# A change to a kernel

A Trainium2 kernel in Tile. Each change is traced through the code before it is run; then its result is given, and at the end why.

## The inputs

From the reference program:

~~~python
D_MODEL = 1024
BATCH = 1
SEQ = 256
DEPTH = 2
GRID_W = 64
CTX_LEN = 256
HEAD_DIM = 64
NA_HEADS = 6
NA_WIN_R = 8
NA_WIN_C = 16
RET_HEADS = 6
RET_CHUNK = 128
POOL_WINDOWS = (2, 4, 8, 16)
POOL_GROUP = 64
NA_WIDTH = NA_HEADS * HEAD_DIM
RET_WIDTH = RET_HEADS * HEAD_DIM
POOL_WIDTH = POOL_GROUP * len(POOL_WINDOWS)
D_MIX = NA_WIDTH + RET_WIDTH + POOL_WIDTH
O_NA_Q = 0
O_NA_K = O_NA_Q + NA_WIDTH
O_NA_V = O_NA_K + NA_WIDTH
O_RET_Q = O_NA_V + NA_WIDTH
O_RET_K = O_RET_Q + RET_WIDTH
O_RET_V = O_RET_K + RET_WIDTH
O_RET_G = O_RET_V + RET_WIDTH
O_POOL = O_RET_G + RET_WIDTH
D_PROJ = O_POOL + POOL_WIDTH
ROPE_BASE = 10000.0
ROPE_PAIRS = HEAD_DIM // 4
PEER_HEADS = 8
PEER_NKEYS = 128
PEER_KEY_DIM = 128
PEER_TOPK = 16
PEER_BLOCK = 128
N_EXPERTS = PEER_NKEYS * PEER_NKEYS
NORM_EPS = 1e-6
NEG_INF = -1e30
kernel_name = 'hybrid_na_retention_pool_peer_dit'
_drawn_inputs = setup_inputs
def setup_inputs(seed: int = 0) -> dict:
    key = jax.random.key(seed)
    ks = jax.random.split(key, 21)
    f32 = jnp.float32
    def nrm(k, shape, scale):
        return jax.random.normal(k, shape, f32) * scale
    base_logit = jnp.log(2.0 ** (5.0 + jnp.arange(RET_HEADS, dtype=f32)) - 1.0)
    return {
        'x': nrm(ks[0], (BATCH, SEQ, D_MODEL), 1.0),
        'c': nrm(ks[1], (BATCH, D_MODEL), 1.0),
        'ctx': nrm(ks[2], (BATCH, CTX_LEN, D_MODEL), 1.0),
        'c_ctx': nrm(ks[3], (D_MODEL,), 1.0),
        'norm1_w': 1.0 + nrm(ks[4], (DEPTH, D_MODEL), 0.02),
        'norm2_w': 1.0 + nrm(ks[5], (DEPTH, D_MODEL), 0.02),
        'w_ada': nrm(ks[6], (DEPTH, D_MODEL, 6 * D_MODEL), 0.5 * D_MODEL ** -0.5),
        'b_ada': nrm(ks[7], (DEPTH, 6 * D_MODEL), 0.01),
        'w_in': nrm(ks[8], (DEPTH, D_MODEL, D_PROJ), D_MODEL ** -0.5),
        'w_out': nrm(ks[9], (DEPTH, D_MIX, D_MODEL), D_MIX ** -0.5),
        'na_rpb': nrm(ks[10], (DEPTH, NA_HEADS, 2 * NA_WIN_R - 1, 2 * NA_WIN_C - 1), 0.02),
        'ret_decay_fwd': base_logit + nrm(ks[11], (DEPTH, RET_HEADS), 0.01),
        'ret_decay_bwd': base_logit + nrm(ks[12], (DEPTH, RET_HEADS), 0.01),
        'ret_gn_w': 1.0 + nrm(ks[13], (DEPTH, RET_WIDTH), 0.02),
        'pool_w': nrm(ks[14], (DEPTH, len(POOL_WINDOWS), POOL_GROUP, POOL_GROUP), POOL_GROUP ** -0.5),
        'pool_scale': 1.0 + nrm(ks[15], (DEPTH, POOL_WIDTH), 0.02),
        'peer_wq': nrm(ks[16], (DEPTH, D_MODEL, PEER_HEADS * 2 * PEER_KEY_DIM), D_MODEL ** -0.5),
        'peer_keys': nrm(ks[17], (DEPTH, 2, PEER_HEADS, PEER_NKEYS, PEER_KEY_DIM), PEER_KEY_DIM ** -0.5),
        'peer_u': nrm(ks[18], (DEPTH, N_EXPERTS, D_MODEL), D_MODEL ** -0.5),
        'peer_v': nrm(ks[19], (DEPTH, N_EXPERTS, D_MODEL), 0.5),
        'final_norm_w': 1.0 + nrm(ks[20], (D_MODEL,), 0.02),
    }
def setup_inputs(seed=0):
    import zlib
    import numpy as np
    out = dict(_drawn_inputs(seed))
    spreads = {}
    factors = {'norm1_w': 4.308,
     'norm2_w': 23.266,
     'b_ada': 2.804,
     'na_rpb': 64.0,
     'ret_gn_w': 7.173,
     'pool_scale': 6.969,
     'final_norm_w': 8.335}
    for name, (base, spread) in spreads.items():
        noise = np.random.default_rng([zlib.crc32(name.encode()), seed]).standard_normal(out[name].shape)
        drawn = base * np.exp(spread * noise) if base else spread * noise
        out[name] = jnp.asarray(drawn.astype(out[name].dtype))
    for name, factor in factors.items():
        out[name] = (out[name] * factor).astype(out[name].dtype)
    return out
~~~

## The kernel

This version passes the check below. Parts that the changes do not touch are left out, as marked.

~~~python
from contextlib import ExitStack, contextmanager
import numpy as np
import concourse.bass as bass
import concourse.tile as tile
from concourse import mybir
from concourse.masks import make_identity
from concourse._compat import with_exitstack
F32 = mybir.dt.float32
F32R = mybir.dt.float32r
BF = mybir.dt.bfloat16
I32 = mybir.dt.int32
U32 = mybir.dt.uint32
AF = mybir.ActivationFunctionType
OP = mybir.AluOpType
AX = mybir.AxisListType
PS = bass.MemoryType.PSUM
DR = bass.MemoryType.DRAM
P = 128
D = 1024
KD = D // P
T = 256
NB = T // P
DEPTH = 2
NH = 6
HD = 64
W6 = NH * HD
# ... lines 27 to 31 left out
QSCALE = HD ** -0.5
class Stream:
    pass
@with_exitstack
def trunk(ctx, tc, A, dbg=None):
    nc = tc.nc
    V, S, G, PE = nc.vector, nc.scalar, nc.gpsimd, nc.tensor
    cst = ctx.enter_context(tc.tile_pool(name="cst", bufs=1))
    per = ctx.enter_context(tc.tile_pool(name="per", bufs=1))
# ... lines 41 to 46 stand in the diff
            for n, (bufs, sp) in kw.items():
                if sp is None:
                    setattr(Q, n, st.enter_context(tc.tile_pool(name=n, bufs=bufs)))
                else:
# ... lines 51 to 57 stand in the diff
        return Q.wk.tile([P, D], F32, name="big", bufs=2)
    def ps_tile():
        return Q.pa.tile([P, 512], F32, name="a")
    def pj_tile():
        return Q.pj.tile([P, 512], F32, name="j")
    ident = cst.tile([P, P], F32, name="ident")
    make_identity(nc, ident)
    ones = cst.tile([P, 1], F32, name="ones")
    G.memset(ones, 1.0)
    iota16 = cst.tile([P, 16], F32, name="iota16")
    nc.sync.dma_start(iota16, A["iota16"])
    rope = cst.tile([P, NB, 64], F32, name="rope")
    nc.sync.dma_start(rope, A["rope"])
    dtab = cst.tile([P, 384], F32, name="dtab")
    nc.sync.dma_start(dtab, A["dtab"])
    etab = cst.tile([P, 4, NB], F32, name="etab")
    nc.sync.dma_start(etab, A["etab"])
    nbias = [cst.tile([P, 512], F32, name=f"nbias{i}") for i in range(2)]
    for t in nbias:
        G.memset(t[:, 256:], 0.0)
    nbi = [0]
    w2T = cst.tile([P, DEPTH, KD], F32, name="w2T")
    nc.sync.dma_start(w2T, A["norm2_wT"])
    iota128 = cst.tile([P, P], F32, name="iota128")
    nc.sync.dma_start(iota128, A["iota128"])
    w1T = cst.tile([P, DEPTH, KD], F32, name="w1T")
    nc.sync.dma_start(w1T, A["norm1_wT"])
    lgx = cst.tile([P, DEPTH, 12], F32, name="lgx")
    nc.sync.dma_start(lgx, A["decay"])
    psc = cst.tile([P, DEPTH, 2], F32, name="psc")
# ... lines 88 to 97 left out
        V.tensor_scalar(ti, v.bitcast(I32), 1, None, op0=OP.logical_shift_right)
        V.tensor_scalar(r.bitcast(I32), ti, -1, 0x5F3759DF, op0=OP.mult, op1=OP.add)
        for _ in range(iters):
# ... lines 101 to 110 left out
    S.activation(ce, ccl, AF.Exp, scale=-1.0)
    V.tensor_scalar(ce, ce, 1.0, None, op0=OP.add)
# ... lines 113 to 117 left out
    V.tensor_scalar(la, lgx, -1.0, None, op0=OP.mult)
    V.tensor_tensor(out=la, in0=la, in1=lgx, op=OP.min)
    S.activation(la, la, AF.Exp)
    V.tensor_scalar(lb, la, 2.0, None, op0=OP.add)
# ... lines 122 to 124 left out
    V.tensor_scalar(lg, lb, 1.0 / 19, 1.0 / 17, op0=OP.mult, op1=OP.add)
# ... lines 126 to 129 left out
    V.tensor_scalar(lb, lgx, 0.0, None, op0=OP.min)
    V.scalar_tensor_tensor(lg, lg, -2.0, lb, op0=OP.mult, op1=OP.add)
    nlg = cst.tile([P, DEPTH, 12], F32, name="nlg")
    V.tensor_scalar(nlg, lg, -1.0, None, op0=OP.mult)
    class Lay:
        pass
    def lay(l):
        L = Lay()
        L.l = l
        L.md = [dr.tile([P, 512], F32, name=f"mods{l}{g}") for g in range(3)]
# ... lines 140 to 146 stand in the diff
                c0 = g * 2048 + h * 1024
                nc.sync.dma_start(w.rearrange("p a b -> p (a b)"), A["w_ada"][L.l, k * P:(k + 1) * P, c0:c0 + 1024])
# ... lines 149 to 154 stand in the diff
        V.tensor_add(m, ps, bt)
        nc.sync.dma_start(L.md[g], m)
        pt = ps_tile()
        for q in range(4):
            PE.transpose(pt[:, q * P:(q + 1) * P], m[:, q * P:(q + 1) * P], ident)
        mv = L.modT[g].rearrange("p r (j q) -> p q j r", j=4)
        for q in range(4):
            V.tensor_copy(mv[:, q], pt[:, q * P:(q + 1) * P].rearrange("p (j z) -> p j z", z=32)[:, :, 0:2])
    def modv(L, vec, r):
        return L.modT[vec // 2][:, r, 8 * (vec % 2):8 * (vec % 2) + 8]
    def bcast_vec(L, vec, r, h, t=None):
        j = (vec % 2) * 2 + h
        t = t2k() if t is None else t
        nc.sync.dma_start(t, L.md[vec // 2][32 * j + r:32 * j + r + 1, :].partition_broadcast(P))
        return t
    def bcast_row(ap):
        t = t2k()
        nc.sync.dma_start(t, ap.partition_broadcast(P))
        return t
    def rms(blocks):
        n = len(blocks)
        ss = sm.tile([P, n], F32, name="ss", tag=f"ss{n}")
        for i, b in enumerate(blocks):
            jk = big()
            S.activation(jk, X[b], AF.Square, accum_out=ss[:, i:i + 1])
        V.tensor_scalar(ss, ss, 1.0 / D, EPS, op0=OP.mult, op1=OP.add)
        return rsqrt(ss, n)
    def put_pair(pair, idx, src):
        hi, lo = pair[0][idx], pair[1][idx]
        S.activation(hi, src, AF.Copy)
        V.tensor_sub(lo, src, hi)
    def norm_T(blocks, pair, mod, L, wT, sc_vec, sh_vec):
# ... lines 187 to 193 left out
        for b0 in blocks[::2]:
            rs = rms([b0, b0 + 1])
            for b in (b0, b0 + 1):
# ... lines 197 to 199 left out
                for q in range(2):
# ... lines 201 to 205 left out
                    for i in range(4):
                        k = q * 4 + i
                        if i % 2:
                            S.activation(t[:, i * P:(i + 1) * P], ps[:, i * P:(i + 1) * P], AF.Identity,
                                         scale=a_ap[:, k:k + 1], bias=b_ap[:, k:k + 1])
# ... lines 211 to 215 left out
    def dec_head(l, h):
        t = Q.fe.tile([P, 384], F32, name="dect", bufs=1)
# ... lines 218 to 221 left out
        S.activation(t, t, AF.Exp)
        V.scalar_tensor_tensor(u, dtab, 0.0, t, op0=OP.is_equal, op1=OP.mult)
        V.tensor_add(t, t, u)
        return t
    def exp_table(l):
        ex = per.tile([P, 2, NB, 12], F32, name="exps")
        for z in range(2):
            for b in range(NB):
                for d_ in range(2):
                    V.tensor_scalar(ex[:, z, b, 6 * d_:6 * d_ + 6], lg[:, l, 6 * d_:6 * d_ + 6],
                                    etab[:, 2 * z + d_, b:b + 1], None, op0=OP.mult)
        S.activation(ex, ex, AF.Exp)
        return ex
    wn = [0]
    def wload(src_ap, n):
        for q in range(4):
            w = Q.wp.tile([P, 2, 512], F32, name="wr", bufs=3)
            nc.sync.dma_start(w[:, :, :n], src_ap[q * 256:(q + 1) * 256, :].rearrange("(k p) c -> p k c", p=P))
            hi = Q.wp.tile([P, 2, 512], F32R, name="whi", bufs=2)
            lo = Q.wp.tile([P, 2, 512], F32R, name="wlo", bufs=2)
            S.activation(hi[:, :, :n], w[:, :, :n], AF.Copy)
            wn[0] += 1
            (G if wn[0] % 4 == 0 else V).tensor_tensor(out=lo[:, :, :n], in0=w[:, :, :n], in1=hi[:, :, :n], op=OP.subtract)
            for k in range(2):
                yield 2 * q + k, hi[:, k, :n], lo[:, k, :n]
    def copy_T(src_list):
        ps = ps_tile()
        n = len(src_list)
        for i, a in enumerate(src_list):
            PE.transpose(ps[:, i * P:(i + 1) * P], a, ident)
        return ps[:, :n * P].rearrange("p (a t) -> p a t", t=P)
    bg = []
    def pump(n=1):
        while bg and n:
            try:
                next(bg[0])
                n -= 1
            except StopIteration:
                bg.pop(0)
    def drain():
        while bg:
            pump(1)
    def proj(src_ap, n, pair, blocks, pm=0):
        hh, hl = pair
        pss = {b: pj_tile() for b in blocks}
        for k, wh, wl in wload(src_ap, n):
            for b in blocks:
                c = slice(b * P, (b + 1) * P)
                PE.matmul(pss[b][:, :n], hh[:, k, c], wh, start=(k == 0), stop=False)
                PE.matmul(pss[b][:, :n], hh[:, k, c], wl, start=False, stop=False)
                PE.matmul(pss[b][:, :n], hl[:, k, c], wh, start=False, stop=(k == KD - 1))
            if k % 2:
                pump(pm)
        return pss
    def proj_T(src_ap, n, pair, t0, N, pm=0):
        hh, hl = pair
        m = n // P
        pss = [pj_tile() for _ in range(m)]
        for k, wh, wl in wload(src_ap, n):
            for i in range(m):
                c = slice(i * P, (i + 1) * P)
                PE.matmul(pss[i][:, :N], wh[:, c], hh[:, k, t0:t0 + N], start=(k == 0), stop=False)
                PE.matmul(pss[i][:, :N], wh[:, c], hl[:, k, t0:t0 + N], start=False, stop=False)
                PE.matmul(pss[i][:, :N], wl[:, c], hh[:, k, t0:t0 + N], start=False, stop=(k == KD - 1))
            if k % 2:
                pump(pm)
        return pss
    def rope_apply(o, ps, b):
        tmp = Q.fe.tile([P, W6], F32, name="ge", bufs=2)
        S.activation(tmp, ps, AF.Copy)
        pv = tmp.rearrange("p (h f u z) -> p h f u z", f=2, u=2, z=16)
        ov = o.rearrange("p (h f u z) -> p h f u z", f=2, u=2, z=16)
        for f in range(2):
            cb = rope[:, b, 16 * f:16 * f + 16].unsqueeze(1).to_broadcast([P, NH, 16])
            sb = rope[:, b, 32 + 16 * f:48 + 16 * f].unsqueeze(1).to_broadcast([P, NH, 16])
            x1, x2 = pv[:, :, f, 0], pv[:, :, f, 1]
            t = t1k()[:, :].rearrange("p (a h z) -> p a h z", a=2, z=16) if False else \
                Q.fe.tile([P, 4, NH, 16], F32, name="rt", bufs=1)
            V.tensor_mul(t[:, 0], x1, cb)
            G.tensor_tensor(out=t[:, 1], in0=x2, in1=sb, op=OP.mult)
            V.tensor_mul(t[:, 2], x1, sb)
            G.tensor_tensor(out=t[:, 3], in0=x2, in1=cb, op=OP.mult)
            V.tensor_sub(ov[:, :, f, 0], t[:, 0], t[:, 1])
            V.tensor_add(ov[:, :, f, 1], t[:, 2], t[:, 3])
    ALL, XB = [0, 1, 2, 3], [2, 3]
    def attention(l, F, b):
        r = 1 if b < 2 else 0
        nk = 2 if r else 4
        kb = [b // 2 * 2, b // 2 * 2 + 1, 0, 1]
        rsum = sm.tile([P, NH], F32, name="rsum")
        po = ps_tile()
        for h in range(NH):
            pr, p0 = h // 2, 64 * (h % 2)
            ps = ps_tile()
            q = F.qT[p0:p0 + 64, pr, b * P:(b + 1) * P]
            mx = sm.tile([P, 1], F32, name="mx")
            pt_ = t2k()
            kx = (b // 2) * T
            PE.matmul(ps[:, 0:256], q, F.kT[p0:p0 + 64, pr, kx:kx + T], start=True, stop=True)
            if not r:
                nb_t = nbias[nbi[0] % 2]
                nbi[0] += 1
                nc.sync.dma_start(nb_t[:, :256], A["na_bias"][l, h, (b % 2) * P:(b % 2) * P + P, :])
                PE.matmul(ps[:, 256:512], q, F.kT[p0:p0 + 64, pr, 0:T], start=True, stop=True)
                sc_ = t2k()
                V.tensor_tensor_reduce(out=sc_, in0=ps, in1=nb_t, scale=1.0, scalar=-3.0e38,
                                       op0=OP.add, op1=OP.max, accum_out=mx)
                V.tensor_scalar(mx, mx, -1.0, None, op0=OP.mult)
                S.activation(pt_, sc_, AF.Exp, bias=mx, accum_out=rsum[:, h:h + 1])
            else:
# ... lines 332 to 338 stand in the diff
                          F.vna[:, kb[i], h * HD:(h + 1) * HD], start=(i == 0), stop=(i == nk - 1))
            yield
        V.reciprocal(rsum, rsum)
# ... lines 342 to 349 stand in the diff
        t0 = b0 * P
        y = Q.fe.tile([P, NB, NH, HD], F32, name="rety", bufs=1)
        if r == 0:
            for b in range(NB):
                for pr in range(3):
                    pc = ps_tile()
                    PE.matmul(pc[:, :256], F.rT[:, pr, t0 + b * P:t0 + (b + 1) * P], F.R[:, pr].rearrange("p h e -> p (h e)"),
                              start=True, stop=True)
                    cr = Q.fe.tile([P, 2, 2, HD], F32, name="t1k", bufs=4)
                    for d_ in range(2):
                        V.tensor_mul(cr[:, d_],
                                     pc[:, :256].rearrange("p (h d e) -> p h d e", h=2, d=2)[:, :, d_],
                                     L.ex[:, 0, b, 6 * d_ + 2 * pr:6 * d_ + 2 * pr + 2].unsqueeze(2).to_broadcast([P, 2, HD]))
                    G.tensor_tensor(out=y[:, b, 2 * pr:2 * pr + 2], in0=cr[:, 0], in1=cr[:, 1], op=OP.add)
                yield
        pin = ps_tile()
        pin2 = ps_tile()
        pin = [pin, pin2]
        for h in range(NH):
            pr, p0 = h // 2, 64 * (h % 2)
            dect = dec_head(l, h)
            ps = ps_tile()
# ... lines 372 to 378 stand in the diff
            for b in range(NB):
                for m in range(NB):
                    PE.matmul(pin[b][:, h * HD:(h + 1) * HD], sd[:, m, b * P:(b + 1) * P],
                              F.rv[:, b0 + m, h * HD:(h + 1) * HD], start=(m == 0), stop=(m == NB - 1))
            yield
        for b in range(NB):
            pv = pin[b][:, :W6].rearrange("p (h d) -> p h d", d=HD)
            if r == 0:
                V.tensor_add(y[:, b], pv, y[:, b])
            else:
                V.tensor_copy(y[:, b], pv)
        yf = y.rearrange("p b h d -> p (b h) d")
        mu = sm.tile([P, NB * NH], F32, name="mu")
        var = sm.tile([P, NB * NH], F32, name="var")
        V.tensor_reduce(out=mu, in_=yf, op=OP.add, axis=AX.X)
        V.tensor_scalar(mu, mu, 1.0 / HD, None, op0=OP.mult)
        V.tensor_sub(yf, yf, mu.unsqueeze(2).to_broadcast([P, NB * NH, HD]))
        sq = big()
        sqv = sq[:, :NB * W6].rearrange("p (a d) -> p a d", d=HD)
        S.activation(sqv, yf, AF.Square)
        V.tensor_reduce(out=var, in_=sqv, op=OP.add, axis=AX.X)
        V.tensor_scalar(var, var, 1.0 / HD, EPS, op0=OP.mult, op1=OP.add)
        rs = rsqrt(var, NB * NH)
        V.tensor_mul(yf, yf, rs.unsqueeze(2).to_broadcast([P, NB * NH, HD]))
# ... lines 403 to 410 stand in the diff
        pwt = Q.fe.tile([P, 2, P], F32, name="t1k", bufs=4)
        nc.sync.dma_start(pwt, A["pool_bd"][l])
        for pr in range(2):
            mt = big().rearrange("p (b g t) -> p b g t", b=NB, g=2)
            nc.sync.dma_start(mt, A["pool_mt"][:, :, 2 * pr:2 * pr + 2, :])
            ps = ps_tile()
            for b in range(NB):
                PE.matmul(ps, pls[b][:, pr * P:(pr + 1) * P], mt[:, b].rearrange("p a t -> p (a t)"),
                          start=(b == 0), stop=(b == NB - 1))
            dT = t1k()
            for hh in range(2):
# ... lines 422 to 430 stand in the diff
        qb = XB if last else ALL
        q0, qn = (T, T) if last else (0, 2 * T)
        F = Stream()
# ... lines 434 to 440 stand in the diff
        F.rT = Q.fe.tile([P, 6, 512], F32, name="rT")
        F.rv = Q.fe.tile([P, 4, W6], F32, name="rv")
        F.sg = Q.fe.tile([P, 4, W6], F32, name="sg")
        F.R = Q.fe.tile([P, 3, 2, P], F32, name="Rst")
        G.memset(F.R, 0.0)
        pss = proj_T(wi[:, 384:768], 384, hT, 0, 512)
        for i in range(3):
            S.activation(F.kT[:, i, :], pss[i], AF.Copy)
        pss = proj(wi[:, 768:1152], 384, hT, ALL)
        for b in ALL:
            S.activation(F.vna[:, b], pss[b][:, :W6], AF.Copy)
# ... lines 452 to 457 stand in the diff
        for b in ALL:
            S.activation(F.rv[:, b], pss[b][:, :W6], AF.Copy)
        rks = []
        pss = proj(wi[:, 1536:1920], 384, hT, ALL, 1)
        for b in ALL:
            o = Q.wk.tile([P, W6], F32, name="rq", bufs=3)
            if b >= 2:
                rope_apply(o, pss[b][:, :W6], b - 2)
            else:
                S.activation(o, pss[b][:, :W6], AF.Copy)
            if b < 2:
                rks.append(o)
            if b in qb:
                S.activation(F.rT[:, 3:6, b * P:(b + 1) * P], copy_T([o[:, i * P:(i + 1) * P] for i in range(3)]),
                             AF.Copy, scale=QSCALE)
            if b == 1:
                for pr in range(3):
                    ps = ps_tile()
                    for c in range(NB):
                        vw = Q.fe.tile([P, 2, 2, HD], F32, name="t1k", bufs=4)
                        for hh in range(2):
                            h = 2 * pr + hh
                            for d_ in range(2):
                                V.tensor_scalar(vw[:, hh, d_], F.rv[:, c, h * HD:(h + 1) * HD],
                                                L.ex[:, 1, c, 6 * d_ + h:6 * d_ + h + 1], None, op0=OP.mult)
                        PE.matmul(ps[:, :256], rks[c][:, pr * P:(pr + 1) * P], vw.rearrange("p a b c -> p (a b c)"),
                                  start=(c == 0), stop=(c == NB - 1))
                    for hh in range(2):
                        S.activation(F.R[hh * 64:(hh + 1) * 64, pr, hh, :],
                                     ps[hh * 64:(hh + 1) * 64, hh * P:(hh + 1) * P], AF.Copy, scale=QSCALE)
        pss = proj(wi[:, 1152:1536], 384, hT, qb, 1)
        for b in qb:
            o = Q.wk.tile([P, W6], F32, name="rq", bufs=3)
            if b >= 2:
                rope_apply(o, pss[b][:, :W6], b - 2)
            else:
                S.activation(o, pss[b][:, :W6], AF.Copy)
            V.tensor_copy(F.rT[:, 0:3, b * P:(b + 1) * P], copy_T([o[:, i * P:(i + 1) * P] for i in range(3)]))
        pss = proj(wi[:, 2304:2688], 384, hT, qb, 1)
        gnw = Q.fe.tile([P, W6], F32, name="ge", bufs=2)
        nc.sync.dma_start(gnw, A["ret_gn_w"][l:l + 1, :].partition_broadcast(P))
        for b in qb:
            e = Q.fe.tile([P, W6], F32, name="ge", bufs=2)
            S.activation(e, pss[b][:, :W6], AF.Exp, scale=-1.0)
            V.tensor_scalar(e, e, 1.0, None, op0=OP.add)
            V.reciprocal(e, e)
            V.tensor_mul(e, e, pss[b][:, :W6])
            G.tensor_tensor(out=F.sg[:, b], in0=e, in1=gnw, op=OP.mult)
        rets = [retention(l, F, L, r) for r in ((0,) if last else (1, 0))]
        for g_ in rets:
            bg.insert(0, g_)
            break
        bg.extend(rets[1:])
        pss = proj(wi[:, 2688:2944], 256, hT, qb, 2)
        pls = {}
        for b in qb:
            o = Q.fe.tile([P, 4 * HD], F32, name="pl", bufs=4)
            S.activation(o, pss[b][:, :256], AF.Copy)
# ... lines 516 to 532 stand in the diff
        V.max_index(out=i16[:, 0:8], in_max=v16[:, 0:8], in_values=vals)
        V.match_replace(out=w[:, :n], in_to_replace=v16[:, 0:8], in_values=vals, imm_value=-3.0e38)
        V.max(out=v16[:, 8:16], in_=w[:, :n])
        V.max_index(out=i16[:, 8:16], in_max=v16[:, 8:16], in_values=w[:, :n])
    def route(v16, i16, pk):
        va = v16.rearrange("p (h t) k -> p h t k", t=2)
        cand_ = big()
        cand = cand_[:, :PH * NC112].rearrange("p (h c) -> p h c", c=NC112)
        V.tensor_tensor(out=cand[:, :, 0:64].rearrange("p h (i j) -> p h i j", j=16),
                        in0=va[:, :, 0, 0:4].unsqueeze(3).to_broadcast([P, PH, 4, 16]),
                        in1=va[:, :, 1, :].unsqueeze(2).to_broadcast([P, PH, 4, 16]), op=OP.add)
        V.tensor_tensor(out=cand[:, :, 64:112].rearrange("p h (i j) -> p h i j", j=4),
                        in0=va[:, :, 0, 4:16].unsqueeze(3).to_broadcast([P, PH, 12, 4]),
                        in1=va[:, :, 1, 0:4].unsqueeze(2).to_broadcast([P, PH, 12, 4]), op=OP.add)
        c16 = Q.fe.tile([P, PH, TK], F32, name="c16", bufs=1)
        ci = Q.fe.tile([P, PH, TK], U32, name="ci", bufs=1)
        for h in range(PH):
            top16(cand[:, h, :], c16[:, h, :], ci[:, h, :], NC112)
        e = Q.fe.tile([P, PH, TK], F32, name="gexp", bufs=1)
        V.tensor_tensor(out=e, in0=c16, in1=c16[:, :, 0:1].to_broadcast([P, PH, TK]), op=OP.subtract)
        S.activation(e, e, AF.Exp)
        gs = sm.tile([P, PH], F32, name="gs")
        V.tensor_reduce(out=gs, in_=e, op=OP.add, axis=AX.X)
        V.reciprocal(gs, gs)
        gate = Q.fe.tile([P, PH, TK], F32, name="gate", bufs=1)
        V.tensor_tensor(out=gate, in0=e, in1=gs.unsqueeze(2).to_broadcast([P, PH, TK]), op=OP.mult)
        ii = [Q.fe.tile([P, PH, TK], I32, name=f"ii{z}", bufs=1) for z in range(4)]
        ci_ = ci.bitcast(I32)
        V.tensor_scalar(ii[0], ci_, 4, None, op0=OP.logical_shift_right)
        V.tensor_scalar(ii[1], ci_, 2, None, op0=OP.logical_shift_right)
        V.tensor_scalar(ii[2], ci_, 3, None, op0=OP.bitwise_and)
        V.tensor_scalar(ii[3], ci_, 12, None, op0=OP.bitwise_and)
        sel_i = Q.fe.tile([P, PH, TK], F32, name="sel_i", bufs=1)
        sel_j = Q.fe.tile([P, PH, TK], F32, name="sel_j", bufs=1)
        V.scalar_tensor_tensor(sel_i, ii[1], -12.0, ii[0], op0=OP.add, op1=OP.max)
        V.scalar_tensor_tensor(sel_j, ci_, 64.0, ii[3], op0=OP.is_lt, op1=OP.mult)
        V.tensor_tensor(out=sel_j, in0=sel_j, in1=ii[2], op=OP.add)
        ib16 = Q.fe.tile([P, 16, 16], BF, name="ib16", bufs=1)
        V.tensor_copy(ib16, i16)
        iv = ib16.rearrange("p (h t) k -> p h t k", t=2)
        idf = []
        for z, sl in ((0, sel_i), (1, sel_j)):
            eq_ = big()
            eq = eq_.bitcast(BF).rearrange("p (h k z) -> p h k z", k=TK, z=16)
            V.tensor_tensor(out=eq, in0=sl.unsqueeze(3).to_broadcast([P, PH, TK, 16]),
                            in1=iota16.unsqueeze(1).unsqueeze(1).to_broadcast([P, PH, TK, 16]), op=OP.is_equal)
            V.tensor_tensor(out=eq, in0=eq, in1=iv[:, :, z, :].unsqueeze(2).to_broadcast([P, PH, TK, 16]), op=OP.mult)
            o = Q.fe.tile([P, PH, TK], F32, name=f"id{z}", bufs=1)
            V.tensor_reduce(out=o, in_=eq, op=OP.add, axis=AX.X)
            idf.append(o)
        flat = lambda t: t.rearrange("p h k -> p (h k)")
        flat = lambda t: t.rearrange("p h k -> p (h k)")
# ... lines 585 to 597 stand in the diff
            nc.sync.dma_start(kT[:, :n], A["keysT"][l, :, s0:s0 + n, :])
            pss = proj_T(A["peer_wq"][l, :, s0 * P:(s0 + n) * P], n * P, h2, t0, N)
            qT = Q.fe.tile([P, 3, 512], F32, name="qrT", bufs=2)
            for i in range(n):
                S.activation(qT[:, i, t0:t0 + N], pss[i][:, :N], AF.Copy)
            for b in blocks:
                ps = ps_tile()
# ... lines 605 to 611 stand in the diff
        return v16, i16
# ... lines 613 to 633 stand in the diff
        LA = 5
        def __init__(self, l, L, h2, gd, blocks):
            self.l, self.L, self.h2, self.gd, self.blocks = l, L, h2, gd, blocks
            self.t0, self.N = blocks[0] * P, len(blocks) * P
            self.ge, self.av = {}, {}
        def first(self, a):
            hh, hl = self.h2
            t = slice(self.t0, self.t0 + self.N)
            ur = Q.du.tile([P, KD, P], F32, name="ur", bufs=2)
            nc.sync.dma_start(ur, A["uT"][self.l, a])
            uh = Q.du.tile([P, KD, P], F32R, name="uh", bufs=2)
            ul = Q.du.tile([P, KD, P], F32R, name="ul", bufs=2)
            S.activation(uh, ur, AF.Copy)
            (G if a % 4 == 3 else V).tensor_tensor(out=ul, in0=ur, in1=uh, op=OP.subtract)
            ps = Q.pS.tile([P, 512], F32, name="s", bufs=2)[:, :self.N]
            for k in range(KD):
                PE.matmul(ps, uh[:, k], hh[:, k, t], start=(k == 0), stop=False)
                PE.matmul(ps, uh[:, k], hl[:, k, t], start=False, stop=False)
                PE.matmul(ps, ul[:, k], hh[:, k, t], start=False, stop=(k == KD - 1))
            ge = Q.du.tile([P, 512], F32, name="ge", bufs=self.LA)[:, :self.N]
            S.activation(ge, ps, AF.Gelu)
            self.ge[a] = ge
        def mid(self, a):
            SB, N = self.SB, self.N
            nch = N // 32
            if a % SB == 0:
                gs = Q.dv.tile([P, 16, SB, 32], F32, name="gs", bufs=2)
                c0 = self.t0 // 32
# ... lines 662 to 677 left out
        def last(self, n, j):
# ... lines 679 to 693 left out
        def run(self, done):
            SB, NA_ = self.SB, P
            nb = len(self.blocks)
            self.y = [Q.dv.tile([P, D], F32, name=f"y{j}") for j in range(nb)]
            for n in range(NA_ // SB):
                for a in range(n * SB, (n + 1) * SB):
                    nxt = a + 1
                    while done < min(nxt + 1, NA_):
                        self.first(done)
                        done += 1
                    self.mid(a)
                for j in range(nb):
                    self.last(n, j)
                for a in range(n * SB, (n + 1) * SB):
                    self.av.pop(a)
            for j, b in enumerate(self.blocks):
                for h in range(2):
                    gb = Q.dv.tile([P, 512], F32, name="gb", bufs=2)
                    bcast_vec(self.L, 5, 1 if b < 2 else 0, h, gb)
                    c = slice(h * 512, (h + 1) * 512)
                    V.tensor_mul(gb, self.y[j][:, c], gb)
                    V.tensor_add(X[b][:, c], X[b][:, c], gb)
    Ls = [lay(l) for l in range(DEPTH)]
    for l in range(DEPTH):
        last = l == DEPTH - 1
        L = Ls[l]
# ... lines 720 to 746 stand in the diff
        rs = rms(XB)
        fw = [bcast_row(A["final_norm_w"][:, hf * 512:(hf + 1) * 512]) for hf in range(2)]
        for b in XB:
            o = big()
            for hf in range(2):
                c = slice(hf * 512, (hf + 1) * 512)
                V.scalar_tensor_tensor(o[:, c], X[b][:, c], rs[:, b - 2:b - 1], fw[hf], op0=OP.mult, op1=OP.mult)
            nc.sync.dma_start(A["out"][(b - 2) * P:(b - 1) * P, :], o)
def layout(inputs):
    f = np.float32
    I = {k: np.asarray(v) for k, v in inputs.items()}
# ... lines 758 to 761 left out
    o["cc"] = cc.reshape(KD, P, 2).transpose(1, 0, 2)
# ... lines 763 to 768 left out
    o["norm1_wT"] = I["norm1_w"].reshape(DEPTH, KD, P).transpose(2, 0, 1)
    o["norm2_wT"] = I["norm2_w"].reshape(DEPTH, KD, P).transpose(2, 0, 1)
    o["iota128"] = np.broadcast_to(np.arange(P, dtype=f)[None], (P, P))
    o["final_norm_w"] = I["final_norm_w"].reshape(1, D)
    o["w_in"] = I["w_in"]
    o["w_out"] = I["w_out"]
# ... lines 775 to 811 left out
def build(nc, arrays, dbg=None):
    A = {k: nc.dram_tensor(f"in_{k}_dram", a.shape, mybir.dt.from_np(a.dtype), kind="ExternalInput").ap()
         for k, a in arrays.items()}
    A["out"] = nc.dram_tensor("out_0_dram", (T, D), F32, kind="ExternalOutput").ap()
# ... lines 816 to 825 left out
~~~

## The check

Each version is built for the chip and then run in the instruction-level simulator with its race detector on. The run must end, and the outputs must be finite and agree with the reference within bounds. A version can fail by a data race, a semaphore race, a deadlock, NaN or inf, wrong values, a read of memory that it has not written, or a refusal by the build. The simulator fills memory that was never written with NaN and refuses most reads of bytes that still belong to an earlier tile. Tile gives a tile its slot at its first write; tiles of one tag take their slots in the order in which the code first writes them, while other ready work may be reordered; a deadlock over slots is found when the kernel is built. The race detector takes semaphore waits and drains, with what follows from them, as order. Queue order serves between TensorE's matmuls and transposes, except in the row-tile case below; on another engine it does not order a compute instruction's write after an earlier compute instruction's read, whatever the distance. It also counts as data races, when nothing orders them, two engines on one PSUM bank and 32-partition quadrant, reads included; two matmuls from different row tiles of one tiling mode into one bank and quadrant; and two Pool instructions in which different Q7 cores both read or both write the same 16 partitions, the cores being counted from each operand's start partition. A wait on an engine's compute instruction covers its earlier compute instructions. Most reads of SBUF or PSUM bytes last written under another tensor's name are refused, padding included.

## Change 1, to the kernel above

~~~diff
--- before.py
+++ after.py
@@ -41,6 +41,7 @@
     sm = ctx.enter_context(tc.tile_pool(name="sm", bufs=4))
     dr = ctx.enter_context(tc.tile_pool(name="dr", bufs=1, space=DR))
     Q = Stream()
+    TB = 10
     @contextmanager
     def pools(**kw):
         with ExitStack() as st:
@@ -51,7 +52,7 @@
                     setattr(Q, n, st.enter_context(tc.tile_pool(name=n, bufs=bufs, space=sp)))
             yield
     def t2k():
-        return Q.wk.tile([P, 512], F32, name="t2k", bufs=5)
+        return Q.wk.tile([P, 512], F32, name="t2k", bufs=TB)
     def t1k():
         return Q.fe.tile([P, 256], F32, name="t1k", bufs=4)
     def big():
@@ -140,7 +141,10 @@
         L.modT = [per.tile([P, 2, 16], F32, name=f"modT{g}", bufs=2) for g in range(3)]
         return L
     def ada(L, g):
-        ps = ps_tile()
+        for _ in ada_g(L, g):
+            pass
+    def ada_g(L, g):
+        ps = Q.pd.tile([P, 512], F32, name="d")
         for k in range(KD):
             for h in range(2):
                 w = Q.wp.tile([P, 2, 512], F32, name="wr", bufs=3)
@@ -149,6 +153,7 @@
                 for j in (2 * h, 2 * h + 1):
                     PE.matmul(ps[32 * j:32 * j + 32, :], cact[:, k, :], w[:, j % 2],
                               start=(k == 0), stop=(k == KD - 1), tile_position=(0, 32 * j))
+            yield
         bt = t2k()
         nc.sync.dma_start(bt, A["b_adaL"][L.l, :, g, :])
         m = t2k()
@@ -332,7 +337,7 @@
                 V.tensor_reduce(out=mx, in_=ps[:, 0:256], op=OP.max, axis=AX.X)
                 V.tensor_scalar(mx, mx, -1.0, None, op0=OP.mult)
                 S.activation(pt_[:, :256], ps[:, :256], AF.Exp, bias=mx, accum_out=rsum[:, h:h + 1])
-            pT = Q.wk.tile([P, 4, P], F32, name="t2k", bufs=5)
+            pT = Q.wk.tile([P, 4, P], F32, name="t2k", bufs=TB)
             S.activation(pT[:, :nk], copy_T([pt_[:, i * P:(i + 1) * P] for i in range(nk)]), AF.Copy)
             for i in range(nk):
                 PE.matmul(po[:, h * HD:(h + 1) * HD], pT[:, i, :],
@@ -342,8 +347,7 @@
         on = Q.fe.tile([P, W6], F32, name="ge", bufs=2)
         V.tensor_mul(on.rearrange("p (h d) -> p h d", d=HD), po[:, :W6].rearrange("p (h d) -> p h d", d=HD),
                      rsum.unsqueeze(2).to_broadcast([P, NH, HD]))
-        put_pair(F.catT, (slice(None), slice(0, 3), slice(b * P, (b + 1) * P)),
-                 copy_T([on[:, i * P:(i + 1) * P] for i in range(3)]))
+        S.activation(F.catT[:, 0:3, b * P:(b + 1) * P], copy_T([on[:, i * P:(i + 1) * P] for i in range(3)]), AF.Copy)
         yield
     def retention(l, F, L, r):
         b0 = 0 if r else 2
@@ -372,7 +376,7 @@
             for m in range(NB):
                 PE.matmul(ps[:, m * 256:(m + 1) * 256], F.rT[p0:p0 + 64, 3 + pr, t0 + m * P:t0 + (m + 1) * P],
                           F.rT[p0:p0 + 64, pr, t0:t0 + T], start=True, stop=True)
-            sd = Q.wk.tile([P, NB, T], F32, name="t2k", bufs=5)
+            sd = Q.wk.tile([P, NB, T], F32, name="t2k", bufs=TB)
             for m in range(NB):
                 off = 128 if m == 0 else 0
                 V.tensor_mul(sd[:, m], ps[:, m * 256:(m + 1) * 256], dect[:, off:off + 256])
@@ -403,8 +407,8 @@
         y2 = y.rearrange("p b h d -> p b (h d)")
         for b in range(NB):
             V.tensor_mul(y2[:, b], y2[:, b], F.sg[:, b0 + b])
-            put_pair(F.catT, (slice(None), slice(3, 6), slice((b0 + b) * P, (b0 + b + 1) * P)),
-                     copy_T([y2[:, b, i * P:(i + 1) * P] for i in range(3)]))
+            S.activation(F.catT[:, 3:6, (b0 + b) * P:(b0 + b + 1) * P],
+                         copy_T([y2[:, b, i * P:(i + 1) * P] for i in range(3)]), AF.Copy)
         yield
     def pooling(l, F, r, pls):
         t0 = 0 if r else T
@@ -422,9 +426,7 @@
                 S.activation(dT[hh * 64:hh * 64 + 64, :], ps[hh * 64:hh * 64 + 64, hh * T:(hh + 1) * T], AF.Copy)
             p2 = ps_tile()
             PE.matmul(p2[:, :T], pwt[:, pr, :], dT, start=True, stop=True)
-            t = t1k()
-            V.tensor_scalar(t, p2[:, :T], psc[:, l, pr:pr + 1], None, op0=OP.mult)
-            put_pair(F.catT, (slice(None), 6 + pr, slice(t0, t0 + T)), t)
+            V.tensor_scalar(F.catT[:, 6 + pr, t0:t0 + T], p2[:, :T], psc[:, l, pr:pr + 1], None, op0=OP.mult)
             yield
     def frontend(l, L, hT):
         last = l == DEPTH - 1
@@ -434,7 +436,7 @@
         wi = A["w_in"][l]
         L.ex = exp_table(l)
         norm_T(ALL, hT, None, L, w1T[:, l], 1, 0)
-        F.catT = (Q.fe.tile([P, KD, 512], F32R, name="cat_hi"), Q.fe.tile([P, KD, 512], F32R, name="cat_lo"))
+        F.catT = Q.fe.tile([P, KD, 512], F32, name="cat")
         F.kT = Q.fe.tile([P, 3, 512], F32, name="kT")
         F.qT = Q.fe.tile([P, 3, 512], F32, name="qT")
         F.vna = Q.fe.tile([P, 4, W6], F32, name="vna")
@@ -452,6 +454,8 @@
         pss = proj_T(wi[:, 0:384], 384, hT, q0, qn)
         for i in range(3):
             S.activation(F.qT[:, i, q0:q0 + qn], pss[i][:, :qn], AF.Copy, scale=QSCALE)
+        if l == 0:
+            bg.append(ada_g(L, 1))
         for b in qb:
             bg.append(attention(l, F, b))
         pss = proj(wi[:, 1920:2304], 384, hT, ALL, 1)
@@ -516,17 +520,20 @@
             pls[b] = o
         for r in ((0,) if last else (1, 0)):
             bg.append(pooling(l, F, r, [pls[0 if r else 2], pls[1 if r else 3]]))
+        drain()
+        for k in (6, 7, 3, 4, 5, 0, 1, 2):
+            put_pair(hT, (slice(None), k, slice(q0, q0 + qn)), F.catT[:, k, q0:q0 + qn])
         if l == 0:
-            ada(L, 1)
-        drain()
+            bg.append(ada_g(L, 2))
         for hf in range(2):
             gb = {r: bcast_vec(L, 2, r, hf) for r in ((0,) if last else (1, 0))}
-            pss = proj(A["w_out"][l, :, hf * 512:(hf + 1) * 512], 512, F.catT, qb)
+            pss = proj(A["w_out"][l, :, hf * 512:(hf + 1) * 512], 512, hT, qb, 2)
             for b in qb:
                 tm = t2k()
                 V.tensor_mul(tm, pss[b], gb[1 if b < 2 else 0])
                 xs = X[b][:, hf * 512:(hf + 1) * 512]
                 V.tensor_add(xs, xs, tm)
+        drain()
     def top16(vals, v16, i16, n):
         w = sm.tile([P, P], F32, name="mrep")
         V.max(out=v16[:, 0:8], in_=vals)
@@ -585,13 +592,13 @@
         ps = ps_tile()
         for z, t in enumerate((idf[0], idf[1], gate)):
             PE.transpose(ps[:, z * P:(z + 1) * P], flat(t), ident)
-        S.activation(pk[:, 0], ps[:, 0:P], AF.Copy, scale=-1.0)
-        V.tensor_copy(pk[:, 3], ps[:, 0:P])
-        V.tensor_copy(pk[:, 1:3], ps[:, P:384].rearrange("p (a t) -> p a t", t=P))
+        V.tensor_copy(pk[:, 0:3], ps[:, :384].rearrange("p (a t) -> p a t", t=P))
+        S.activation(pk[:, 3], ps[:, P:2 * P], AF.Copy, scale=-1.0)
+        S.activation(pk[:, 4], ps[:, 0:P], AF.Copy, scale=-1.0)
     def route_scores(l, h2, blocks):
         t0, N = blocks[0] * P, len(blocks) * P
-        v16 = {b: Q.fe.tile([P, 16, 16], F32, name=f"v16_{b}") for b in blocks}
-        i16 = {b: Q.fe.tile([P, 16, 16], U32, name=f"i16_{b}") for b in blocks}
+        v16 = {b: Q.fv.tile([P, 16, 16], F32, name=f"v16_{b}") for b in blocks}
+        i16 = {b: Q.fv.tile([P, 16, 16], U32, name=f"i16_{b}") for b in blocks}
         for s0 in (0, 3, 6, 9, 12, 15):
             n = min(3, 16 - s0)
             kT = Q.wk.tile([P, 3, P], F32, name="rq", bufs=3)
@@ -605,7 +612,7 @@
                 for i in range(n):
                     PE.matmul(ps[:, i * P:(i + 1) * P], qT[:, i, b * P:(b + 1) * P], kT[:, i, :],
                               start=True, stop=True)
-                scs = Q.wk.tile([P, 4, P], F32, name="t2k", bufs=5)
+                scs = Q.wk.tile([P, 4, P], F32, name="t2k", bufs=TB)
                 S.activation(scs[:, :n], ps[:, :n * P].rearrange("p (a t) -> p a t", t=P), AF.Copy)
                 for i in range(n):
                     top16(scs[:, i, :], v16[b][:, s0 + i, :], i16[b][:, s0 + i, :], P)
@@ -613,21 +620,28 @@
     def gate_block(gd, b, pk):
         for tcn in range(4):
             st = Q.fe.tile([P, P, 32], F32, name="gst")
-            for q in range(8):
-                ps = ps_tile()
-                for i in range(4):
-                    c = tcn * 32 + q * 4 + i
-                    oa = Q.fe.tile([P, P], F32, name="oa", bufs=4)
-                    ob = Q.fe.tile([P, P], F32, name="ob", bufs=4)
-                    if c % 10 in (1, 5, 8):
-                        S.activation(oa, iota128, AF.Abs, bias=pk[:, 0, c:c + 1])
-                        S.activation(oa, oa, AF.Relu, scale=-1.0, bias=ones)
-                    else:
-                        (V if c % 10 in (0, 3, 6) else G).tensor_scalar(oa, iota128, pk[:, 3, c:c + 1], None, op0=OP.is_equal)
-                    V.tensor_scalar(ob, iota128, pk[:, 1, c:c + 1], pk[:, 2, c:c + 1], op0=OP.is_equal, op1=OP.mult)
-                    PE.matmul(ps[:, i * P:(i + 1) * P], ob, oa, start=True, stop=True)
-                S.activation(st[:, :, 4 * q:4 * q + 4].rearrange("p a t -> p t a"),
-                             ps.rearrange("p (t a) -> p t a", a=P), AF.Copy)
+            for q8 in range(4):
+                c0 = tcn * 32 + q8 * 8
+                for q in range(2):
+                    ps = ps_tile()
+                    for i in range(4):
+                        c = c0 + q * 4 + i
+                        ob = Q.fe.tile([P, P], F32, name="ob", bufs=8)
+                        oa = Q.fe.tile([P, P], F32, name="oa", bufs=8)
+                        if c % 8 in (0, 3):
+                            S.activation(oa, iota128, AF.Abs, bias=pk[:, 4, c:c + 1])
+                            S.activation(oa, oa, AF.Relu, scale=-1.0, bias=ones)
+                        else:
+                            G.tensor_scalar(oa, iota128, pk[:, 0, c:c + 1], None, op0=OP.is_equal)
+                        if c % 8 in (2, 6):
+                            S.activation(ob, iota128, AF.Abs, bias=pk[:, 3, c:c + 1])
+                            S.activation(ob, ob, AF.Relu, scale=-2.0, bias=pk[:, 2, c:c + 1])
+                        else:
+                            V.tensor_scalar(ob, iota128, pk[:, 1, c:c + 1], pk[:, 2, c:c + 1], op0=OP.is_equal, op1=OP.mult)
+                        PE.matmul(ps[:, i * P:(i + 1) * P], ob, oa, start=True, stop=True)
+                    t0 = q8 * 8 + q * 4
+                    S.activation(st[:, :, t0:t0 + 4].rearrange("p a t -> p t a"),
+                                 ps.rearrange("p (t a) -> p t a", a=P), AF.Copy)
             nc.sync.dma_start(gd[b * 4 + tcn], st)
     class Dense:
         SB = 4
@@ -720,27 +734,29 @@
         qb = XB if last else ALL
         with pools(hp=(1, None)):
             hT = (Q.hp.tile([P, KD, 512], F32R, name="h_hi"), Q.hp.tile([P, KD, 512], F32R, name="h_lo"))
-            with pools(wp=(2, None), wk=(2, None), fe=(1, None), pj=(4, PS), pa=(4, PS)):
+            with pools(wp=(2, None), wk=(2, None), fe=(1, None), pj=(4, PS), pa=(3, PS), pd=(1, PS)):
                 if l == 0:
                     ada(L, 0)
                 frontend(l, L, hT)
-                if l == 0:
-                    ada(L, 2)
                 norm_T(qb, hT, None, L, w2T[:, l], 4, 3)
             gd = dr.tile([16, P, P, 32], F32, name=f"gd{l}")
             dn = Dense(l, L, hT, gd, qb)
             with pools(du=(1, None), pS=(1, PS)):
-                with pools(fe=(1, None), wk=(2, None), wp=(2, None), pj=(3, PS), pa=(3, PS)):
-                    v16, i16 = route_scores(l, hT, qb)
-                    for a in range(dn.LA - 1):
-                        dn.first(a)
-                    for b in qb:
-                        pk = Q.fe.tile([P, 4, P], F32, name="pk", bufs=2)
-                        route(v16[b], i16[b], pk)
-                        gate_block(gd, b, pk)
-                    if not last:
-                        for g in range(3):
-                            ada(Ls[l + 1], g)
+                with pools(fv=(1, None)):
+                    with pools(fe=(1, None), wk=(2, None), wp=(2, None), pj=(3, PS), pa=(2, PS), pd=(1, PS)):
+                        v16, i16 = route_scores(l, hT, qb)
+                        for a in range(2):
+                            dn.first(a)
+                        if not last:
+                            for g in range(3):
+                                ada(Ls[l + 1], g)
+                    with pools(fe=(1, None), wk=(2, None), pa=(6, PS)):
+                        for b in qb:
+                            pk = Q.fe.tile([P, 5, P], F32, name="pk", bufs=2)
+                            route(v16[b], i16[b], pk)
+                            gate_block(gd, b, pk)
+                        for a in range(2, dn.LA - 1):
+                            dn.first(a)
                 with pools(dv=(1, None), po=(1, PS)):
                     dn.run(dn.LA - 1)
     with pools(wk=(2, None)):
~~~

### Trace

1. The hunks in order.
 - `TB = 10` sets the tag `t2k` from 5 to 10 slots of 2 KiB in the `wk` pools that use it.
 - `ada` becomes a driver of the generator `ada_g`, whose accumulator moves from `ps_tile()` to `Q.pd`. It yields once per `k`.
 - `attention` and `retention` get `bufs=TB`; their outputs go by one `S.activation` a block into a single F32 `F.catT`.
 - `pooling` writes `F.catT[:, 6 + pr, ...]` directly from PSUM.
 - `frontend` makes `cat` one tile of 16 KiB in place of two. It appends `ada_g(L, 1)` ahead of the attentions, drains earlier, splits `catT` into `hT`, queues `ada_g(L, 2)` and pumps it in the output projection.
 - `route` gets five `pk` rows in a new order; `v16` and `i16` move to `Q.fv`; `gate_block` is rewritten.
 - The pools: the front end has `pj=4, pa=3, pd=1`; routing is split into `pj=3, pa=2, pd=1` and then `pa=6`.

2. Space. `wk` grows by 5 × 2 KiB = 10 KiB, while `cat` in the front end loses 16 KiB, so that scope shrinks. The routing scope is split in two, so `gst` (16 KiB) and the one-hot tiles no longer coexist with `wp` and `qrT`. PSUM holds 4+3+1 = 8 banks in the front end; with `pS` at `bufs=2`, routing holds 2+3+2+1 = 8 and then 2+6 = 8. The PSUM page gives 8 banks per partition, so these counts fit exactly.

3. `ada_g` in the background. `ps = Q.pd.tile(...)` has one slot. `ada(L, 0)` ends before `frontend`, and its last reader of `ps` is `V.tensor_add(m, ps, bt)`, so the next generator gets the slot after that. The `wr` tiles come from three slots and each is consumed at once by the following matmuls; nothing holds a `wr` tile across a yield. The four column tiles write partitions 32j of one bank, in different quadrants. This closes.

4. `pa` falls from 4 to 3. Question: how many tiles of tag `a` can be live together? `attention` has `po = ps_tile()`, written from head 0 and last read by `V.tensor_mul(on..., po...)` after all six heads: one slot held throughout, plus one for scores or for `copy_T` at a time. `retention` has `pin` and `pin2`, both written in every head by `PE.matmul(pin[b][:, h * HD:...])` and read only after head 5: two slots held, plus one for `ps`. Each generator alone fits in 3. Both together need 1+2+1 = 4.

5. Can both be open? `pump` always advances `bg[0]`, which would finish one generator before the next. But `frontend` does `bg.insert(0, g_)`, putting the first retention in front of whatever is at index 0, even if that is half run. The pumps before this point must be counted.

6. Layer 0, trips by hand. `bg` = [ada_g, att0, att1, att2, att3] after the q projection. A `proj` with `pm=1` pumps at k = 1, 3, 5, 7, so 4 times. Four such calls follow: columns 1920, 1536, 1152 and 2304. That is 16 advances, since `n -= 1` is done only after a successful `next`.
 - `ada_g` yields 8 times: advances 1 to 8.
 - Advance 9 runs the tail of `ada_g` (its StopIteration costs nothing) and then head 0 of att0. An attention yields 6 times for heads and once at the end, so 7: advances 9 to 15.
 - Advance 16 pops att0 and runs head 0 of att1.

 att1 is therefore suspended after head 0, with its `po` written and its reader not yet traced.

7. The insertion. `rets` for layer 0 is in the order r = 1, then r = 0. `bg` becomes [ret1, att1, att2, att3, ret0]. The next `proj` (2688, `pm=2`) pumps 8 times and starts with ret1. For r = 1 the cross part is skipped. The order of first writes under tag `a` is:
 - `po` of att1: slot A.
 - earlier short tiles of att1 head 0 and of the `copy_T` calls: released by their readers.
 - `ps` of ret1 head 0: slot B, freed once both `V.tensor_mul(sd[:, m], ...)` have read it.
 - `pin[0]`: slot C.
 - `pin[1]`: slot B after that release.
 - `ps` of ret1 head 1: A, B and C are all held.

8. Can any of the three be freed? `pin[0]` and `pin[1]` are read after head 5, and the matmuls of head 1 into them need `sd` of head 1, which comes from the very `ps` that waits. `po` is freed after att1's heads 1 to 5; head 1 begins with its own `ps = ps_tile()`, first written later in code than ret1's `ps`, and tiles of one tag are first written in code order. Even overtaking would not help, since it too would need a fourth slot. The cycle is closed: `ps` waits for `po`, whose reader waits for a tile behind `ps`.

9. Control on the old code: without `ada_g`, 16 = 7 + 7 + 2, so att2 was suspended after head 1 while ret1 ran. That needed 4 slots, and `pa=(4, PS)` gave 4. The old count sat exactly at its limit and agrees with the analysis.

10. Remaining places, briefly. `G.tensor_scalar(oa, iota128, pk[:, 0, ...])` reads SBUF only, legal for Pool. `pk` rows 0 to 2 hold idf0, idf1 and gate; rows 3 and 4 hold −idf1 and −idf0, matching the biases. `S.activation(ob, ob, AF.Relu, scale=-2.0, bias=gate)` gives gate at distance 0; at distance 1 or more it gives relu(gate − 2) or less, zero since the gate is a softmax value at most 1. The values hold.

11. `put_pair(hT, ...)` overwrites `hT` after `drain()`; all projections of `hT` are traced earlier, and Tile orders a write after earlier reads. `F.catT` is fully written for columns `q0:q0+qn` by the drained generators. `v16` in `fv` outlives the first `fe`. No fault here.

12. Weighing: the only fault found is the slot cycle on tag `a` in layer 0, certain on every schedule because the order is fixed by trace order and the slot count. It should be met when the kernel is scheduled at build, before any value is computed. The forecast is a deadlock over PSUM slots.

Verdict before the run: it deadlocks (chance of passing: 4 in 100).

### Result

The version deadlocked.

~~~text
DeadlockException: Deadlock detected!
Tile exps_17008 (needed by I-17009, InstTensorScalarPtr from kernel.py::236) is waiting for a slot of tag 'exps' (without tag= or offset=, a tile's tag is its name) of pool 'per' (bufs=1); all of that tag's slots are held by exps_258.
Tile a_1702 (needed by I-1703, InstMatmult from kernel.py::377) is waiting for a slot of tag 'a' (without tag= or offset=, a tile's tag is its name) of pool 'pa' (bufs=3); all of that tag's slots are held by a_1598, a_1674, a_1675.
Tile dect_1742 (needed by I-1744, InstTensorScalarPtr from kernel.py::224) is waiting for a slot of tag 'dect' (without tag= or offset=, a tile's tag is its name) of pool 'fe' (bufs=1); all of that tag's slots are held by dect_1694.
Tile whi_2628 (needed by I-2630, InstActivation from kernel.py::247) is waiting for a slot of tag 'whi' (without tag= or offset=, a tile's tag is its name) of pool 'wp' (bufs=2); all of that tag's slots are held by whi_2535, whi_2582.
Tile wr_2782 (needed by I-2783, InstDMACopy from kernel.py::244) is waiting for a slot of tag 'wr' (without tag= or offset=, a tile's tag is its name) of pool 'wp' (bufs=3); all of that tag's slots are held by wr_2626, wr_2672, wr_2738.
If the tiles on a line above must be live at the same time, raise bufs= for their tag or give some of them another tag.
  line 839, in kernel: build(nc, arrays)
  line 832, in build: with tile.TileContext(nc) as tc:
~~~

## Trying a fix

Steps 6 to 8 found this fault: `a_1702` is the next `ps` of ret1, `a_1598` the `po` of suspended att1, and `a_1674` and `a_1675` the two `pin` tiles, against bufs=3. Inserting behind `bg[0]` lets an open attention finish first, without a ninth bank.

~~~diff
--- before.py
+++ after.py
@@ -510,5 +510,5 @@
         rets = [retention(l, F, L, r) for r in ((0,) if last else (1, 0))]
         for g_ in rets:
-            bg.insert(0, g_)
+            bg.insert(1, g_)
             break
         bg.extend(rets[1:])
~~~

In layer 0 att1 now finishes before ret1 opens, so tag `a` needs two held `pin` tiles and one `ps`: exactly 3. In layer 1 both attentions are exhausted before the insertion. The generators touch disjoint slices of `F.catT`, so their order does not alter values, and PSUM stays at 8 banks. The remaining risk is a second fault in the later pools or the rewritten `gate_block`, which scheduling had not completed; none shows in the printed lines. Chance of passing: 88 in 100.

The patched version passed the check.

The run confirms that letting the half-run attention finish first closes the slot cycle with 3 slots; the patched version was not run on a chip. It cures the fault and keeps `pa=3`, `pd=1` and the background `ada_g`. It gives up only the retention's place in front of the open attention in layer 0. The other hunks passed together, and no run tested one alone. No further place to mend shows in the printed lines.

## Why change 1 failed

The deciding rule comes from the message and the check: a tag has only its `bufs` slots, and tiles of one tag are first written in code order. The holders of all of a tag's slots can never give them up when the last reader of each needs, directly or through other work, the waiting tile or a tile of the same tag that comes after it in that order. A reader that stands later in the code but needs neither may still be moved ahead. Before the change, `pa=(4, PS)` protected these lines: the old kernel too had a suspended attention at the insertion, and its four slots just sufficed.

On a chip. The build stops while the instructions are being ordered, so no program exists and nothing reaches a chip.

The trace in hindsight. Steps 4 to 8 decided it, and they hold. The counts recompute: 4 × 4 = 16 advances, 8 + 7 + 1 = 16, and 1 + 2 + 1 = 4 slots against 3. Step 9's count for the old kernel, 7 + 7 + 2 = 16, also holds.

The failing version never reached steps 10 and 11 with values. The patched version keeps the `pk` rows, `gate_block` and `put_pair(hT, ...)` as the change wrote them, and it passed, which agrees with both steps. None of the deciding steps rested on left-out lines.

To carry over. When a change shrinks a pool shared by suspended generators, or changes which of them are open together, count for each tag the tiles that each holds across its `yield`s, and add the short tiles that the running generator needs at once (here one) before comparing with `bufs`. Recount the pumps to see which generators are half run at an `insert(0, ...)`.
